# A change to a kernel

A Trainium2 kernel in Tile. Each change is traced through the code before it is run; then its result is given, and at the end why.

## The inputs

From the reference program:

~~~python
D_MODEL = 1024
BATCH = 1
SEQ = 256
DEPTH = 1
HEAD_DIM = 64
N_HEADS = D_MODEL // HEAD_DIM
N_HEADS_SB = N_HEADS // 2
N_HEADS_DIL = N_HEADS - N_HEADS_SB
D_SB = N_HEADS_SB * HEAD_DIM
D_DIL = N_HEADS_DIL * HEAD_DIM
DIL_PATTERNS = ((128, 1), (512, 4), (2048, 16))
BLOCK = 128
N_BUCKETS = 32
MAX_DISTANCE = 2048
N_EXPERTS = 16
N_GROUPS = 4
EXPERTS_PER_GROUP = N_EXPERTS // N_GROUPS
TOP_K = 2
D_FF_EXPERT = 1024
ALPHA = (2.0 * DEPTH) ** 0.25
BETA = (8.0 * DEPTH) ** -0.25
LN_EPS = 1e-5
NEG_INF = -1e30
kernel_name = "hymba_style_sb_dilated_grouped_moe_deepnorm"
_drawn_inputs = setup_inputs
def setup_inputs(seed: int = 0) -> dict:
    key = jax.random.key(seed)
    ks = jax.random.split(key, 20)
    f32 = jnp.float32
    d = D_MODEL
    s_in = d ** -0.5
    nrm = lambda k, shape: jax.random.normal(k, shape, f32)
    x = nrm(ks[0], (BATCH, SEQ, d))
    def qkv_cols(k, width):
        kq, kk, kv = jax.random.split(k, 3)
        return [nrm(kq, (DEPTH, d, width)) * s_in,
                nrm(kk, (DEPTH, d, width)) * s_in,
                nrm(kv, (DEPTH, d, width)) * (s_in * BETA)]
    w_in = jnp.concatenate(qkv_cols(ks[1], D_SB) + qkv_cols(ks[2], D_DIL), axis=-1)
    g_sb = 1.0 + 0.05 * nrm(ks[3], (DEPTH, D_SB))
    g_dil = 1.0 + 0.05 * nrm(ks[4], (DEPTH, D_DIL))
    w_out = nrm(ks[5], (DEPTH, d, d)) * (s_in * BETA)
    ln1_g = 1.0 + 0.05 * nrm(ks[6], (DEPTH, d))
    ln1_b = 0.02 * nrm(ks[7], (DEPTH, d))
    ln2_g = 1.0 + 0.05 * nrm(ks[8], (DEPTH, d))
    ln2_b = 0.02 * nrm(ks[9], (DEPTH, d))
    rel_bias = 0.5 * nrm(ks[10], (N_BUCKETS, N_HEADS_DIL))
    w_router = nrm(ks[11], (d, N_EXPERTS)) * s_in
    b_router = 0.01 * nrm(ks[12], (N_EXPERTS,))
    w_gate = nrm(ks[13], (DEPTH, N_EXPERTS, d, D_FF_EXPERT)) * s_in
    w_up = nrm(ks[14], (DEPTH, N_EXPERTS, d, D_FF_EXPERT)) * (s_in * BETA)
    w_down = nrm(ks[15], (DEPTH, N_EXPERTS, D_FF_EXPERT, d)) * (D_FF_EXPERT ** -0.5 * BETA)
    return {"x": x, "w_in": w_in, "g_sb": g_sb, "g_dil": g_dil, "w_out": w_out,
            "ln1_g": ln1_g, "ln1_b": ln1_b, "ln2_g": ln2_g, "ln2_b": ln2_b,
            "rel_bias": rel_bias, "w_router": w_router, "b_router": b_router,
            "w_gate": w_gate, "w_up": w_up, "w_down": w_down}
def setup_inputs(seed=0):
    import zlib
    import numpy as np
    out = dict(_drawn_inputs(seed))
    spreads = {}
    factors = {'ln2_b': 2.858, 'b_router': 6.426, 'g_sb': 2.72}
    for name, (base, spread) in spreads.items():
        noise = np.random.default_rng([zlib.crc32(name.encode()), seed]).standard_normal(out[name].shape)
        drawn = base * np.exp(spread * noise) if base else spread * noise
        out[name] = __import__('jax').numpy.asarray(drawn.astype(out[name].dtype))
    for name, factor in factors.items():
        out[name] = (out[name] * factor).astype(out[name].dtype)
    return out
~~~

## The kernel

This version passes the check below.

~~~python
import math
from collections import defaultdict
from contextlib import ExitStack
from functools import partial
import numpy as np
import concourse.bass as bass
import concourse.tile as tile
from concourse import bacc, bass_utils, mybir
from concourse.bass import ds
from concourse._compat import with_exitstack
F32 = mybir.dt.float32
I32 = mybir.dt.int32
AF = mybir.ActivationFunctionType
ALU = mybir.AluOpType
AX = mybir.AxisListType
D = 1024
T = 256
NT = T // 128
DH = 64
HG = 8
NP = HG // 2
NB = 32
MAX_DIST = 2048
PATTERNS = ((128, 1), (512, 4), (2048, 16))
E = 16
GRP = 4
EPG = E // GRP
FF = 1024
CAP = 64
ALPHA = 2.0 ** 0.25
LN_EPS = 1e-5
RMS_EPS = 1e-6
NEG = -1e30
C_ID, C_IOTA, C_EPS, C_N = 0, 128, 192, 194
R_EL, R_GW, R_LT, R_N = 0, 64, 80, 208
A_BD, A_MASK, A_REL, A_N = 0, 128, 512, 896
def constants():
    i = np.arange(128)
    c = np.zeros((128, C_N), np.float32)
    c[:, C_ID:C_ID + 128] = np.eye(128)
    c[:, C_IOTA:C_IOTA + CAP] = np.arange(1, CAP + 1)[None, :]
    c[:, C_EPS] = RMS_EPS
    c[:, C_EPS + 1] = LN_EPS
    r = np.zeros((128, R_N), np.float32)
    e = np.arange(EPG)
    r[:, R_EL:R_EL + 64] = np.tile((e[None, :] < e[:, None]).reshape(-1), GRP)[None, :]
    r[:, R_GW:R_GW + E] = np.repeat(np.arange(GRP, 0, -1), EPG)[None, :]
    r[:, R_LT:R_LT + 128] = i[:, None] < i[None, :]
    a = np.zeros((128, A_N), np.float32)
    a[:, A_BD:A_BD + 128] = (i[:, None] // DH == i[None, :] // DH) / DH
    strict = np.where(i[None, :] < i[:, None], 0.0, NEG)
    a[:, A_MASK:A_MASK + 384] = np.concatenate([strict, np.zeros((128, 128)), strict], 1)
    rel = a[:, A_REL:]
    d = 255 - np.arange(384)
    dp = np.maximum(d, 0)
    exact = NB // 2
    large = exact + (np.log(np.maximum(dp, 1).astype(np.float32) / np.float32(exact))
                     / np.float32(math.log(MAX_DIST / exact)) * (NB - exact)).astype(np.int32)
    bucket = np.where(dp < exact, dp, np.minimum(large, NB - 1))
    rel[bucket, np.arange(384)] = 1.0
    n = sum(((d >= 0) & (d <= w) & (d % r_ == 0)).astype(np.int32) for w, r_ in PATTERNS)
    rel[NB] = np.where(n > 0, np.log(np.maximum(n, 1).astype(np.float64)), NEG)
    return c, r, a
EARLY = 18
LATE = 3
ONCE = 2
W_IN, W_OUT = 12, 4
ALONE, PAIRED = 2, 96
FIRST = 8
LATER = 40
CUT = 128
PIECES = ((4, 4, 4, 4, 4), (4, 4, 4, 4, 2))
LAG = 3
BANKS = {"mm": 3, "z": 2, "tr": 1, "om": 2}
SPARE = 6
@with_exitstack
def trunk(ctx: ExitStack, tc: tile.TileContext, x, w_in, g_sb, g_dil, w_out, ln1_g, ln1_b, ln2_g, ln2_b,
          rel_bias, w_router, b_router, w_gate, w_up, w_down, cst_d, rou_d, att_d, out):
    nc = tc.nc
    x, out = x[0], out[0]
    w_in, w_out = w_in[0], w_out[0]
    w_exp = [w_gate[0], w_up[0], w_down[0]]
    def pool(stack, name, bufs=1, **kw):
        return stack.enter_context(tc.tile_pool(name=name, bufs=bufs, reuse_waits="tile", **kw))
    base = pool(ctx, "base")
    dram = pool(ctx, "dram", space=bass.MemoryType.DRAM)
    ps = pool(ctx, "ps", space=bass.MemoryType.PSUM)
    def bank(name):
        return ps.tile([128, 512], F32, name=name, bufs=BANKS[name])
    def follow(i, after, reason):
        tc.add_manual_dep(i.ins, after.ins.name, mybir.DependencyInfo(mybir.DependencyClass.NoSync,
                                                                      mybir.DependencyReason.DATA), reason=reason)
    late = []
    def slot(i):
        p = base if i < EARLY or i == EARLY + LATE else late[0]
        return p.tile([128, 2, D], F32, name=f"s{i}")
    OT, YS = EARLY + LATE, EARLY + LATE + 1
    def load_win(i, col, parts=(4, 4), between={}):
        src = w_in[:, col:col + 512].rearrange("(j p) f -> p j f", j=8)
        halves = [slot(2 * i + h).rearrange("p a b -> p (a b)").rearrange("p (j f) -> p j f", j=4) for h in range(2)]
        j = 0
        for n in parts:
            if j in between:
                between[j]()
            nc.sync.dma_start(halves[j // 4][:, j % 4:j % 4 + n], src[:, j:j + n])
            j += n
        return lambda j: halves[j // 4][:, j % 4]
    def warm(p, a, n, after=None):
        for i in range(n):
            i = nc.tensor.matmul(p[:, 0:128], a, a, start=True, stop=True)
            if after:
                follow(i, after, "in the wait that comes next")
    xs = base.tile([128, NT, D], F32, name="xs")
    cst = base.tile([128, C_N], F32, name="cst")
    def load_x(t, c):
        nc.sync.dma_start(xs[:, t, c * 512:(c + 1) * 512], x[t * 128:(t + 1) * 128, c * 512:(c + 1) * 512])
    load_x(0, 0)
    nc.scalar.dma_start(cst, cst_d)
    nc.scalar.preload_act_table_set("natural_log_exp_and_others")
    c_vs = load_win(0, 1024, (1, 1, 2, 2, 2), {2: lambda: load_x(0, 1)})
    load_x(1, 0)
    load_x(1, 1)
    ident = cst[:, C_ID:C_ID + 128]
    iota = cst[:, C_IOTA:C_IOTA + CAP]
    eps_rms = cst[:, C_EPS:C_EPS + 1]
    eps_ln = cst[:, C_EPS + 1:C_EPS + 2]
    ln_col = base.tile([128, 2, 8], F32, name="ln_col")
    ln1 = base.tile([128, 2, D], F32, name="ln1")
    pos1 = base.tile([128, NT, E], F32, name="pos1")
    gate = base.tile([128, NT, E], F32, name="gate")
    gate_ov = base.tile([128, NT, E], F32, name="gate_ov")
    cnt_i = base.tile([128, E], I32, name="cnt_i")
    most_i = base.tile([128, 1], I32, name="most_i")
    def picked(pair, t):
        pick = late[0].tile([128, 2, CAP], F32, name=f"pick{t}", bufs=1)
        i = nc.vector.tensor_tensor(pick, iota[:, None, :].to_broadcast([128, 2, CAP]),
                                    pos1[:, t, 2 * pair:2 * pair + 2][:, :, None].to_broadcast([128, 2, CAP]),
                                    op=ALU.is_equal)
        if pair:
            follow(i, turned[-1], "the pair before has been gathered")
        return pick.rearrange("p a b -> p (a b)")
    def gather(xp, t):
        pick = picked(0, t)
        for j in range(8):
            nc.tensor.matmul(xp[j // 4][:, j % 4 * 128:(j % 4 + 1) * 128], xs[:, t, j::8], pick,
                             start=t == 0 and j % 4 == 0, stop=t == NT - 1 and j % 4 == 3, skip_group_check=True)
    def turned_back(dst, src, j):
        return nc.vector.tensor_scalar(dst, src, ln_col[:, 0, j:j + 1], ln_col[:, 1, j:j + 1],
                                       op0=ALU.mult, op1=ALU.add)
    turned = []
    def by_model():
        return late[0].tile([128, 8, 128], F32, name="xg", bufs=1)
    def gathered(xp):
        xg = by_model()
        for j in range(8):
            turned.append(turned_back(xg[:, j], xp[j // 4][:, j % 4 * 128:(j % 4 + 1) * 128], j))
        return xg
    seq = [(e, m, j) for e in range(E) for m in range(3) for j in range(8)]
    starts = [*range(0, ALONE, 2), *range(ALONE + 1, PAIRED, 2), *range(PAIRED, len(seq), 2)]
    todo = [seq[n:n + 1 if n == PAIRED - 1 else n + 2] for n in starts]
    todo[-16:] = todo[-12:-4] + [[(e, 2, 2 * q)] for q in range(4) for e in (E - 2, E - 1)]
    order, rest = [], []
    ring = {}
    def source(e, m):
        return w_exp[m][e].rearrange("(p j) f -> p j f", j=8)
    def load_columns(s, e, q):
        s = s.rearrange("p a b -> p (a b)").rearrange("p (j f) -> p j f", j=8)
        src = source(e, 2)[:, :, q * 256:(q + 1) * 256]
        def part(s, src, lo, hi, n):
            for j in range(0, 8, n):
                nc.sync.dma_start(s[:, j:j + n, lo:hi], src[:, j:j + n, lo:hi])
        split = 256 - CUT if q == 3 else 256
        part(s, src, 0, split, PIECES[e - E][q])
        if e == E - 2:
            rest.append((s, src))
        elif split < 256:
            part(*rest[-1], split, 256, PIECES[0][4])
            part(s, src, split, 256, PIECES[1][4])
        return s
    def load(g, i, s=None):
        s = slot(i) if s is None else s
        e, m, j = g[0]
        if e >= E - 2 and m == 2:
            ring[e, j // 2] = load_columns(s, e, j // 2)
            return
        if len(g) == 2 and g[1] == (e, m, j + 1):
            nc.sync.dma_start(s, source(e, m)[:, j:j + 2])
        else:
            for a, (e, m, j) in enumerate(g):
                nc.sync.dma_start(s[:, a], source(e, m)[:, j])
        for a, row in enumerate(g):
            ring[row] = s[:, a], i if a == len(g) - 1 else None
    def load_next(i):
        if todo:
            load(todo.pop(0), i)
        else:
            order.append(i)
    def taken(row, refill=True):
        i = ring.pop(row)[1]
        if refill and i is not None and i < EARLY + LATE:
            load_next(i)
        return i
    def widened(p, row, xg, i):
        w = ring[row][0].rearrange("p (q c r) -> p c q r", c=2, r=4)
        j = row[2]
        for c in range(2):
            nc.tensor.matmul(p[c * CAP:(c + 1) * CAP], xg[:, j, i * CAP:(i + 1) * CAP], w[:, c],
                             start=j == 0, stop=j == 7)
    def ln_rows(dst, g, b):
        for i, v in enumerate((g, b)):
            nc.scalar.dma_start(dst[0:1, i], v)
            nc.gpsimd.partition_broadcast(dst[:, i], dst[0:1, i])
    with ExitStack() as mix:
        p_o = pool(mix, "p_o", side="right")
        oT = slot(OT).rearrange("p a b -> p (a b)").rearrange("p (n t) -> p n t", n=2 * NP)
        rou = p_o.tile([128, R_N], F32, name="rou")
        wr = p_o.tile([128, 8, E], F32, name="wr")
        br = p_o.tile([128, E], F32, name="br")
        g_row = p_o.tile([3 * HG, 128], F32, name="g_row")
        gT = p_o.tile([128, 3 * HG], F32, name="gT")
        ones = p_o.tile([128, 128], F32, name="ones")
        nc.vector.memset(ones, 1.0)
        warm(bank("tr"), ones, 6)
        with ExitStack() as att:
            sb = pool(att, "p_x", side="right")
            wk = pool(att, "att", 2)
            xT = sb.tile([128, 8, T], F32, name="xT")
            ac = wk.tile([128, A_N], F32, name="ac", bufs=1)
            nc.sync.dma_start(ac, att_d)
            nc.sync.dma_start(g_row[0:4], g_sb.rearrange("o (t p) -> (o t) p", p=128))
            nc.sync.dma_start(g_row[4:8], g_dil.rearrange("o (t p) -> (o t) p", p=128))
            nc.sync.dma_start(g_row[8:16], ln1_g.rearrange("o (t p) -> (o t) p", p=128))
            nc.sync.dma_start(g_row[16:24], ln1_b.rearrange("o (t p) -> (o t) p", p=128))
            rb = wk.tile([128, HG], F32, name="rb", bufs=1)
            nc.gpsimd.memset(rb, 0.0)
            nc.gpsimd.memset(rb[32:33], 1.0)
            nc.sync.dma_start(rb[0:NB], rel_bias)
            c_qs, c_ks = [load_win(i, c) for i, c in ((1, 0), (2, 512))]
            nc.sync.dma_start(wr, w_router.rearrange("(j p) e -> p j e", p=128))
            nc.sync.dma_start(br, bass.AP(tensor=b_router.tensor, offset=b_router.offset, ap=[[0, 128], [1, E]]))
            nc.sync.dma_start(ln_col[:, 0], ln1_g.rearrange("o (p j) -> (o p) j", j=8))
            nc.sync.dma_start(ln_col[:, 1], ln1_b.rearrange("o (p j) -> (o p) j", j=8))
            nc.sync.dma_start(rou, rou_d)
            ln_rows(ln1, ln1_g, ln1_b)
            nc.vector.tensor_scalar(ln1[:, 1], ln1[:, 1], ALPHA, None, op0=ALU.mult)
            c_vd, c_qd, c_kd = [load_win(i, c) for i, c in ((3, 2560), (4, 1536), (5, 2048))]
            wo = []
            for k in range(W_OUT):
                s = slot(W_IN + k)
                nc.sync.dma_start(s, w_out[k * 256:(k + 1) * 256].rearrange("(k p) d -> p k d", p=128))
                wo.append(s)
            def turn_x(t, j4):
                p = bank("mm")
                for j in range(4):
                    d = (j4 * 4 + j) * 128
                    i = nc.tensor.transpose(p[:, j * 128:(j + 1) * 128], xs[:, t, d:d + 128], ident)
                if t == j4 == 0:
                    warm(bank("tr"), ones, 3, i)
                dst = xT[:, j4 * 4:j4 * 4 + 4, t * 128:(t + 1) * 128]
                nc.any.tensor_copy(dst, p.rearrange("p (j k) -> p j k", j=4))
            turns = {(0, 0): (0, 0), (0, 2): (0, 1), (0, 7): (1, 0), (1, 2): (1, 1)}
            def values(w):
                v = sb.tile([128, NT, 512], F32, name="vv", bufs=2)
                for t in range(NT):
                    p = bank("mm")
                    for j in range(8):
                        if w is c_vs and (t, j) in turns:
                            turn_x(*turns[t, j])
                        nc.tensor.matmul(p, xT[:, j, t * 128:(t + 1) * 128], w(j), start=j == 0, stop=j == 7)
                    nc.any.tensor_copy(v[:, t], p)
                return v
            def keyed(w, i, name, scale, back=False):
                p = bank("mm")
                for j in range(8):
                    nc.tensor.matmul(p[:, 0:T], w(j)[:, i * 128:(i + 1) * 128], xT[:, j], start=j == 0, stop=j == 7)
                r = wk.tile([128, T], F32, name=name)
                if scale:
                    src = p[:, 0:T].rearrange("p (t q) -> p t q", t=NT)
                    nc.scalar.activation(r.rearrange("p (t q) -> p t q", t=NT), src[:, :, ::-1] if back else src,
                                         AF.Copy, scale=DH ** -0.5)
                else:
                    nc.vector.tensor_copy(r, p[:, 0:T])
                return r
            def logits(q, k):
                zs = [bank("z")[:, 0:384] for hh in range(2)]
                for lo, hi, kn in ((0, 128, 128), (128, 384, 256)):
                    for hh in range(2):
                        r = slice(hh * DH, (hh + 1) * DH)
                        t = lo // 128
                        nc.tensor.matmul(zs[hh][:, lo:hi], q[r, t * 128:(t + 1) * 128], k[r, 0:kn],
                                         start=True, stop=True)
                return zs
            def transposed(a, back=False):
                p = bank("tr")[:, 0:384]
                for b in range(3):
                    nc.tensor.transpose(p[:, b * 128:(b + 1) * 128], a[:, b * 128:(b + 1) * 128], ident)
                r = wk.tile([128, 384], F32, name="aT")
                src = p.rearrange("p (b q) -> p b q", b=3)
                nc.any.tensor_copy(r.rearrange("p (b q) -> p b q", b=3), src[:, :, ::-1] if back else src)
                return r
            def stick(z):
                zm = wk.tile([128, 384], F32, name="zm")
                nc.vector.tensor_tensor(zm, z, ac[:, A_MASK:A_MASK + 384], op=ALU.add)
                l = wk.tile([128, 384], F32, name="l")
                nc.vector.scalar_tensor_tensor(l, zm, -1.0, zm, op0=ALU.mult, op1=ALU.min)
                nc.scalar.activation(l, l, AF.Exp)
                nc.scalar.activation(l, l, AF.Ln, bias=1.0)
                nc.vector.scalar_tensor_tensor(l, zm, 0.0, l, op0=ALU.max, op1=ALU.add)
                s = wk.tile([128, 384], F32, name="s")
                for lo, hi in ((0, 128), (128, 384)):
                    nc.vector.tensor_tensor_scan(s[:, lo:hi][:, ::-1], l[:, lo:hi][:, ::-1],
                                                 zero.to_broadcast([128, hi - lo]), 0.0, op0=ALU.add, op1=ALU.add)
                nc.vector.tensor_tensor(s, zm, s, op=ALU.subtract)
                nc.scalar.activation(s, s, AF.Exp)
                return transposed(s)
            vec_d = dram.tile([HG, 384], F32, name="vec_d")
            def bias_vector():
                pvec = bank("mm")
                nc.tensor.matmul(pvec[0:HG, 0:384], rb, ac[:, A_REL:A_REL + 384], start=True, stop=True)
                vec = wk.tile([HG, 384], F32, name="vec", bufs=1)
                nc.scalar.copy(vec, pvec[0:HG, 0:384])
                nc.gpsimd.dma_start(vec_d, vec)
                pg = bank("mm")
                nc.tensor.transpose(pg[:, 0:3 * HG], g_row, ident[0:3 * HG, 0:3 * HG])
                nc.vector.tensor_copy(gT, pg[:, 0:3 * HG])
            def bias(h):
                f = wk.tile([128, 256], F32, name="f")
                nc.gpsimd.dma_start(f, bass.AP(tensor=vec_d.tensor, offset=vec_d.offset + h * 384,
                                               ap=[[1, 128], [1, 256]]))
                return f
            def dilated(z, f):
                st = wk.tile([128, 6], F32, name="st")
                l = wk.tile([128, 384], F32, name="l")
                s = wk.tile([128, 384], F32, name="s")
                spans = ((0, 128), (128, 384))
                for t, (lo, hi) in enumerate(spans):
                    nc.vector.tensor_tensor_reduce(l[:, lo:hi], z[:, lo:hi], f[:, 256 - (hi - lo):], 1.0, -3e38,
                                                   ALU.add, ALU.max, st[:, t:t + 1])
                nc.vector.tensor_scalar(st[:, 0:2], st[:, 0:2], -1.0, None, op0=ALU.mult)
                for t, (lo, hi) in enumerate(spans):
                    nc.scalar.activation(s[:, lo:hi], l[:, lo:hi], AF.Exp, bias=st[:, t:t + 1],
                                         accum_out=st[:, 2 + t:3 + t])
                nc.vector.reciprocal(st[:, 4:6], st[:, 2:4])
                for t, (lo, hi) in enumerate(spans):
                    nc.vector.tensor_scalar(s[:, lo:hi], s[:, lo:hi], st[:, 4 + t:5 + t], None, op0=ALU.mult)
                return transposed(s, True)
            zero = wk.tile([128, 1], F32, name="zero", bufs=1)
            nc.gpsimd.memset(zero, 0.0)
            def group(w_q, w_k, w_v, dil):
                v = values(w_v)
                for i in range(NP):
                    if not dil and i == 0:
                        bias_vector()
                    q = keyed(w_q, i, "q", True, dil)
                    k = keyed(w_k, i, "k", False)
                    fs = [bias(2 * i + hh) for hh in range(2)] if dil else None
                    zs = logits(q, k)
                    o = bank("om")
                    for hh in range(2):
                        h = 2 * i + hh
                        a = dilated(zs[hh], fs[hh]) if dil else stick(zs[hh])
                        c = slice(h * DH, (h + 1) * DH)
                        r = slice(hh * DH, (hh + 1) * DH)
                        nc.tensor.matmul(o[r, 0:T], v[:, 0, c], a[:, 0:256], start=True, stop=False)
                        nc.tensor.matmul(o[r, 128:T], v[:, 1, c], a[:, 256:384], start=False, stop=True)
                    sq = wk.tile([128, T], F32, name="sq", bufs=1)
                    nc.scalar.activation(sq, o[:, 0:T], AF.Square)
                    m = bank("om")
                    nc.tensor.matmul(m[:, 0:T], ac[:, A_BD:A_BD + 128], sq, start=True, stop=True)
                    rs = wk.tile([128, T], F32, name="rs", bufs=1)
                    nc.scalar.activation(rs, m[:, 0:T], AF.Ln, bias=eps_rms)
                    nc.scalar.activation(rs, rs, AF.Exp, scale=-0.5)
                    n = i + (NP if dil else 0)
                    nc.vector.scalar_tensor_tensor(oT[:, n], o[:, 0:T], gT[:, n:n + 1], rs, op0=ALU.mult, op1=ALU.mult)
            group(c_qs, c_ks, c_vs, False)
            group(c_qd, c_kd, c_vd, True)
        late.append(pool(ctx, "late"))
        first = [todo.pop(FIRST) for _ in range(ONCE)]
        for i in range(W_IN + W_OUT, EARLY):
            load_next(i)
        for i in range(W_IN):
            load_next(i)
        load(first[0], YS)
        for i in range(LATE):
            load_next(EARLY + i)
        wk = pool(mix, "post", 2, side="right")
        load(seq[ALONE:ALONE + 1], None, wk.tile([128, 1, D], F32, name="one", bufs=1))
        wg = wk.tile([128, 8, E], F32, name="wg", bufs=1)
        sums = wk.tile([128, 2, E], F32, name="sums", bufs=1)
        for i, w in enumerate((wg, wr)):
            nc.vector.tensor_tensor(w, wr, gT[:, HG * (i + 1):HG * (i + 2)][:, :, None].to_broadcast([128, 8, E]),
                                    op=ALU.mult)
            nc.vector.tensor_reduce(sums[:, i], w.rearrange("p j e -> p e j"), axis=AX.X, op=ALU.add)
        lp = bank("om")
        nc.tensor.matmul(lp[:, 0:2 * E], ones, sums.rearrange("p a e -> p (a e)"), start=True, stop=True)
        nc.vector.tensor_copy(sums[:, 0], lp[:, 0:E])
        nc.vector.tensor_tensor(sums[:, 1], br, lp[:, E:2 * E], op=ALU.add)
        parts = [[(0, 512), (512, 1024)], [(0, 512), (512, 896), (896, 1024)]]
        pr = [[bank("z" if lo > 512 * (1 - t) else "mm") for lo, hi in parts[t]] for t in range(NT)]
        def project(t, n, ks):
            lo, hi = parts[t][n]
            for k in ks:
                nc.tensor.matmul(pr[t][n][:, 0:hi - lo], oT[:, k, t * 128:(t + 1) * 128],
                                 wo[k // 2][:, k % 2, lo:hi], start=k == 0, stop=k == 7)
        def small(name, *shape):
            return wk.tile([128, *shape], F32, name=name)
        for t in range(NT):
            for n in range(len(parts[t])):
                project(t, n, range(0, 4))
        for i in range(W_OUT // 2):
            load_next(W_IN + i)
        hots = small("hot", NT, E)
        for t in range(NT):
            st = wk.tile([128, 3, 6], F32, name="bst")
            mv = wk.tile([128, 4], F32, name="mv")
            nT = by_model()
            lp = bank("om")
            def land(n):
                s = xs[:, t, slice(*parts[t][n])]
                nc.vector.scalar_tensor_tensor(s, s, ALPHA, pr[t][n][:, 0:parts[t][n][1] - parts[t][n][0]],
                                               op0=ALU.mult, op1=ALU.add)
                nc.vector.bn_stats(st[:, n], s)
            def turn(n, p):
                lo, hi = parts[t][n]
                for j in range(lo, hi, 128):
                    nc.tensor.transpose(p[:, j - lo:j - lo + 128], xs[:, t, j:j + 128], ident)
                nc.scalar.copy(nT[:, lo // 128:hi // 128], p[:, 0:hi - lo].rearrange("p (j c) -> p j c", c=128))
            def route(n):
                for j in range(parts[t][n][0] // 128, parts[t][n][1] // 128):
                    nc.tensor.matmul(lp[:, 0:E], nT[:, j], wg[:, j], start=j == 0, stop=j == 7)
            last = len(parts[t]) - 1
            for n in range(last):
                project(t, n, range(4, 8))
            land(0)
            turn(0, bank("tr"))
            project(t, last, range(4, 8))
            for n in range(1, last + 1):
                land(n)
                turn(n, bank("z" if n < last else "tr"))
            for n in range(last + 1):
                route(n)
            if t == NT - 1:
                load(first[1], OT)
                for i in range(W_OUT // 2, W_OUT):
                    load_next(W_IN + i)
            nc.vector.bn_aggr(mv[:, 0:2], st[:, 0:len(parts[t])].rearrange("p a b -> p (a b)"))
            rs = mv[:, 2:3]
            nc.scalar.activation(rs, mv[:, 1:2], AF.Ln, bias=eps_ln)
            nc.scalar.activation(rs, rs, AF.Exp, scale=-0.5)
            nc.vector.scalar_tensor_tensor(mv[:, 3:4], mv[:, 0:1], -1.0, rs, op0=ALU.mult, op1=ALU.mult)
            z = small("lg", E)
            p = small("p", E)
            st = small("rst", 5)
            nc.vector.scalar_tensor_tensor(z, sums[:, 0], mv[:, 3:4], sums[:, 1], op0=ALU.mult, op1=ALU.add)
            nc.vector.scalar_tensor_tensor(z, lp[:, 0:E], rs, z, op0=ALU.mult, op1=ALU.add)
            nc.vector.tensor_reduce(st[:, 0:1], z, axis=AX.X, op=ALU.max, negate=True)
            last_exp = nc.scalar.activation(p, z, AF.Exp, bias=st[:, 0:1])
            nc.scalar.activation(xs[:, t], xs[:, t], AF.Identity, scale=rs, bias=mv[:, 3:4])
            pe = p.rearrange("p (g e) -> p g e", g=GRP)
            ze = z.rearrange("p (g e) -> p g e", g=GRP)
            other = ze[:, :, None, :].to_broadcast([128, GRP, EPG, EPG])
            own = ze[:, :, :, None].to_broadcast([128, GRP, EPG, EPG])
            cmp = small("cmp", E, 2, EPG)
            ties = cmp[:, :, 1].rearrange("p (g a) b -> p g a b", g=GRP)
            before = rou[:, R_EL:R_EL + 64].rearrange("p (g a b) -> p g a b", g=GRP, a=EPG)
            nc.vector.tensor_tensor(ties, other, own, op=ALU.is_equal)
            nc.vector.tensor_tensor(cmp[:, :, 0].rearrange("p (g a) b -> p g a b", g=GRP), other, own, op=ALU.is_gt)
            nc.vector.tensor_tensor(ties, ties, before, op=ALU.mult)
            rank = small("rank", GRP, EPG)
            nc.vector.tensor_reduce(rank.rearrange("p g e -> p (g e)"), cmp.rearrange("p e a b -> p e (a b)"),
                                    axis=AX.X, op=ALU.add)
            top = small("top", GRP, EPG)
            nc.vector.scalar_tensor_tensor(top, rank, 1.5, pe, op0=ALU.is_lt, op1=ALU.mult)
            two = small("two", E)
            nc.vector.tensor_scalar(two, rank.rearrange("p g e -> p (g e)"), 1.5, None, op0=ALU.is_lt)
            gs = small("gs", 2, GRP)
            nc.vector.tensor_reduce(gs[:, 0], top, axis=AX.X, op=ALU.add)
            nc.vector.tensor_reduce(st[:, 1:2], gs[:, 0], axis=AX.X, op=ALU.max)
            nc.vector.scalar_tensor_tensor(gs[:, 1], gs[:, 0], st[:, 1:2], rou[:, R_GW:R_GW + E:EPG],
                                           op0=ALU.is_ge, op1=ALU.mult)
            nc.vector.tensor_reduce(st[:, 2:3], gs[:, 1], axis=AX.X, op=ALU.max)
            hot = hots[:, t]
            nc.vector.scalar_tensor_tensor(hot, rou[:, R_GW:R_GW + E], st[:, 2:3], two,
                                           op0=ALU.is_equal, op1=ALU.mult)
            pp = bank("om")
            for b in range(t):
                nc.tensor.matmul(pp[:, 0:E], ones, hots[:, b], start=b == 0, stop=False)
            nc.tensor.matmul(pp[:, 0:E], rou[:, R_LT:R_LT + 128], hot, start=t == 0, stop=True)
            nc.vector.scalar_tensor_tensor(pos1[:, t], pp[:, 0:E], 1.0, hot, op0=ALU.add, op1=ALU.mult)
            if t == 0:
                xp = [bank("mm") for j4 in range(2)]
            if t:
                gather(xp, t)
            with tc.high_priority(offset=-LATER):
                if not t:
                    gather(xp, t)
                nc.vector.scalar_tensor_tensor(gate[:, t], p, 1.0, hot, op0=ALU.mult, op1=ALU.mult,
                                               accum_out=st[:, 3:4])
                nc.vector.reciprocal(st[:, 4:5], st[:, 3:4])
                nc.vector.tensor_scalar(gate[:, t], gate[:, t], st[:, 4:5], None, op0=ALU.mult)
                nc.vector.scalar_tensor_tensor(gate_ov[:, t], pos1[:, t], CAP + 0.5, gate[:, t],
                                               op0=ALU.is_gt, op1=ALU.mult)
        xg = gathered(xp)
        with tc.high_priority(offset=-LATER):
            pp = bank("om")
            for t in range(NT):
                nc.tensor.matmul(pp[:, 0:E], ones, hots[:, t], start=t == 0, stop=t == NT - 1)
            nc.vector.tensor_copy(cnt_i, pp[:, 0:E])
            mostf = small("mostf", 1)
            nc.vector.tensor_reduce(mostf, pp[:, 0:E], axis=AX.X, op=ALU.max)
            nc.vector.tensor_copy(most_i, mostf)
            warm(bank("z"), ident, 5)
        gate0 = bank("mm")
        for row in seq[:ALONE + 1]:
            widened(gate0, row, xg, 0)
            taken(row)
    wk = pool(ctx, "exp", side="right")
    def table(name, after):
        follow(nc.scalar.preload_act_table_set(name), after, "one function set after another")
    table("silu_and_others", last_exp)
    most = nc.values_load(most_i[0:1, 0:1], min_val=0, max_val=T)
    held, fin = [], []
    acc = ys2 = last_silu = None
    toks = [slice(t * 128, (t + 1) * 128) for t in range(NT)]
    def quarters(v, c):
        return v.rearrange("p (h c f) -> p c h f", h=2, c=2)[:, c]
    def both(p):
        return p.rearrange("p (h f) -> p h f", h=2)
    class Gather:
        def __init__(self, pair):
            self.pair = pair
            self.pick = [None] * NT
            self.xp = [None, None]
            self.xt = [None, None]
            self.xg = None
        def rows(self, c, t):
            if self.pick[t] is None:
                self.pick[t] = picked(self.pair, t)
            if not t:
                self.xp[c] = bank("z")
            nc.tensor.matmul(self.xp[c], self.pick[t], xs[:, t, c * 512:(c + 1) * 512], start=t == 0, stop=t == NT - 1)
            if t == NT - 1:
                nc.scalar.copy(ys2[:, 1, c * 512:(c + 1) * 512], self.xp[c])
        def turn(self, h):
            if not h:
                self.xg = by_model()
            p = bank("z")
            for j in range(4 * h, 4 * h + 4):
                nc.tensor.transpose(p[:, j % 4 * 128:(j % 4 + 1) * 128], ys2[:, 1, j::8], ident)
            for j in range(4 * h, 4 * h + 4):
                turned.append(turned_back(self.xg[:, j], p[:, j % 4 * 128:(j % 4 + 1) * 128], j))
    backs = {}
    def put_back(pair):
        p = bank("z")
        for t in range(NT):
            wp = wk.tile([128, 2, CAP], F32, name=f"wp{t}", bufs=1)
            for i in range(2):
                e = 2 * pair + i
                nc.vector.tensor_scalar(wp[:, i], iota, pos1[:, t, e:e + 1], gate[:, t, e:e + 1],
                                        op0=ALU.is_equal, op1=ALU.mult)
            nc.tensor.transpose(p[:, t * 128:(t + 1) * 128], wp.rearrange("p a b -> p (a b)"), ident)
        backs[pair] = wk.tile([128, T], F32, name="back", bufs=1)
        nc.any.tensor_copy(backs[pair], p[:, 0:T])
    def spread(pair, t, c):
        p = bank("om")
        nc.tensor.matmul(p, backs[pair][:, toks[t]], ys2[:, 0, c * 512:(c + 1) * 512], start=True, stop=True)
        a = acc[:, t, c * 512:(c + 1) * 512]
        nc.vector.tensor_tensor(a, a, p, op=ALU.add)
    def residual():
        nonlocal acc
        acc = slot(OT)
        for t in range(NT):
            nc.vector.scalar_tensor_tensor(acc[:, t], xs[:, t], ALPHA, ln1[:, 0], op0=ALU.mult, op1=ALU.mult)
            nc.gpsimd.tensor_tensor(acc[:, t], acc[:, t], ln1[:, 1], op=ALU.add)
    def settle(t, c):
        if not c:
            fin.append([bank(("om", "z")[t]) for _ in range(2)])
        nc.tensor.matmul(both(fin[t][c]), ident, quarters(acc[:, t], c), start=True, stop=False,
                         skip_group_check=True)
    def expert(e, xg, others):
        nonlocal last_silu, ys2
        i = e % 2
        def other(*place):
            for f in others.pop(place, ()):
                f()
        gu = []
        for m in range(2):
            p = gate0 if e == m == 0 else bank("mm")
            for j in range(ALONE + 1 if e == m == 0 else 0, 8):
                other("gu"[m], j)
                widened(p, (e, m, j), xg, i)
                hold = e == SPARE and m == 0 and j < 6
                s = taken((e, m, j), not hold)
                if hold and s is not None:
                    held.append(s)
            gu.append(p)
        h = wk.tile([128, 512], F32, name="h", bufs=1)
        last_silu = nc.scalar.activation(h, gu[0], AF.Silu)
        other("t", 0)
        p = bank("mm")
        hT = wk.tile([128, 4, 2, CAP], F32, name="hT", bufs=2)
        for rs in (range(0, 2), range(2, 4)):
            a, b = (v.rearrange("p (q r) -> p q r", r=4)[:, :, rs[0]:rs[0] + 2] for v in (h, gu[1]))
            nc.vector.tensor_tensor(a, a, b, op=ALU.mult)
            for r in rs:
                nc.tensor.transpose(p[:, r * 128:(r + 1) * 128], h[:, r::4], ident)
            nc.scalar.copy(hT[:, rs[0]:rs[0] + 2].rearrange("p r c s -> p (r c s)"),
                           p[:, rs[0] * 128:rs[0] * 128 + 256])
        if e < E - 2:
            y = bank("tr")
            for j in range(8):
                other("d", j)
                w = ring[e, 2, j][0]
                for c in range(2):
                    nc.tensor.matmul(y[c * CAP:(c + 1) * CAP], hT[:, j % 4, j // 4], w[:, c * 512:(c + 1) * 512],
                                     start=j == 0, stop=j == 7)
                taken((e, 2, j))
            if e == 0:
                ys2 = slot(YS)
                residual()
            for c in range(2):
                nc.any.tensor_copy(ys2[i * CAP:(i + 1) * CAP, 0, c * 512:(c + 1) * 512], y[c * CAP:(c + 1) * CAP])
        assert not others, others
        return hT
    def pairs(first, end):
        nonlocal xg
        for pair in range(first, end):
            a, b = defaultdict(list), defaultdict(list)
            if pair > first:
                for n, (t, c) in enumerate((t, c) for t in range(NT) for c in range(2)):
                    a["g", 2 + n].append(partial(spread, pair - 1, t, c))
            a["u", 2].append(partial(put_back, pair))
            if pair < E // 2 - 1:
                nxt = Gather(pair + 1)
                if pair:
                    a["t", 0].append(partial(nxt.rows, 0, 0))
                else:
                    b["g", 4].append(partial(nxt.rows, 0, 0))
                b["u", 0].append(partial(nxt.rows, 0, 1))
                b["u", 4].append(partial(nxt.rows, 1, 0))
                b["t", 0].append(partial(nxt.rows, 1, 1))
                b["d", 3].append(partial(nxt.turn, 0))
                b["d", 4].append(partial(nxt.turn, 1))
            else:
                a["t", 0].append(partial(settle, 0, 0))
                b["g", 4].append(partial(settle, 0, 1))
                b["u", 0].append(partial(settle, 1, 0))
                b["t", 0].append(partial(settle, 1, 1))
            hTs = [expert(2 * pair + i, xg, o) for i, o in enumerate((a, b))]
            if pair < E // 2 - 1:
                xg = nxt.xg
        if end < E // 2:
            for t in range(NT):
                for c in range(2):
                    spread(end - 1, t, c)
        return hTs
    with tc.manual_schedule(engines={mybir.EngineType.PE}):
        pairs(0, SPARE // 2 + 1)
    overflow(tc, most, held, slot, bank, xs, ident, turned_back, cnt_i, gate_ov, w_exp, acc)
    for i in held:
        load_next(i)
    with tc.manual_schedule(engines={mybir.EngineType.PE}):
        hTs = pairs(SPARE // 2 + 1, E // 2)
    back = backs[E // 2 - 1]
    ln2, last = slot(order.pop(0)), slot(order.pop(0))
    ln_rows(ln2, ln2_g, ln2_b)
    table("natural_log_exp_and_others", last_silu)
    edges = [0, 256, 512, 768, D - CUT, D]
    chunks = list(zip(edges, edges[1:]))
    st = [wk.tile([128, len(chunks), 6], F32, name="bst", bufs=2) for t in range(NT)]
    def land(n, after):
        lo, hi = chunks[n]
        for t in range(NT):
            p = fin[t][lo // 256 % 2][:, lo // 512 * 256 + lo % 256:][:, 0:hi - lo]
            i = nc.tensor.matmul(p, back[:, toks[t]], last[:, 0, lo:hi], start=False, stop=True,
                                 skip_group_check=True)
            follow(i, after, "the rows are on their way meanwhile")
            nc.vector.bn_stats(st[t][:, n], p)
        return i
    for n, (lo, hi) in enumerate(chunks):
        y = bank("mm")[:, 0:hi - lo]
        for step in range(8 + LAG):
            for c, j in ((0, step), (1, step - LAG)):
                if not 0 <= j < 8:
                    continue
                w = ring[E - 2 + c, lo // 256][:, j, lo % 256:][:, 0:hi - lo]
                i = nc.tensor.matmul(y[c * CAP:(c + 1) * CAP], hTs[c][:, j % 4, j // 4], w, start=j == 0, stop=j == 7)
                if n and step == LAG and c == 0:
                    follow(i, landed, "the rows before land first")
            if n and step == LAG - 1:
                landed = land(n - 1, i)
        nc.scalar.copy(last[:, 0, lo:hi], y)
    land(len(chunks) - 1, i)
    mvs = [wk.tile([128, 4], F32, name="mv", bufs=2) for t in range(NT)]
    for mv, s in zip(mvs, st):
        stats = nc.vector.bn_aggr(mv[:, 0:2], s.rearrange("p a b -> p (a b)"))
        nc.scalar.activation(mv[:, 2:3], mv[:, 1:2], AF.Ln, bias=eps_ln)
        nc.scalar.activation(mv[:, 2:3], mv[:, 2:3], AF.Exp, scale=-0.5)
        nc.vector.scalar_tensor_tensor(mv[:, 3:4], mv[:, 0:1], -1.0, mv[:, 2:3], op0=ALU.mult, op1=ALU.mult)
    for t, c in ((0, 0), (1, 1), (0, 1), (1, 0)):
        s, g, b, o = (quarters(v, c) for v in (acc[:, t], ln2[:, 0], ln2[:, 1], out[toks[t]]))
        f = both(fin[t][c])
        mv = mvs[t]
        if t == c == 1:
            nc.scalar.activation(s, f, AF.Identity, scale=mv[:, 2:3], bias=mv[:, 3:4])
        for h in ((slice(0, 1), slice(1, 2)) if t else (slice(0, 2),)):
            if t == c == 1:
                nc.gpsimd.tensor_tensor(s[:, h], s[:, h], g[:, h], op=ALU.mult)
                nc.gpsimd.tensor_tensor(s[:, h], s[:, h], b[:, h], op=ALU.add)
            else:
                i = nc.vector.scalar_tensor_tensor(s[:, h], f[:, h], mv[:, 0:1], g[:, h],
                                                   op0=ALU.subtract, op1=ALU.mult)
                if t == c == 0:
                    follow(i, stats, "all deviations first")
                nc.vector.scalar_tensor_tensor(s[:, h], s[:, h], mv[:, 2:3], b[:, h], op0=ALU.mult, op1=ALU.add)
            (nc.scalar if t == c == 1 else nc.sync).dma_start(o[:, h], s[:, h])
def overflow(tc, most, slots, slot, bank, xs, ident, turned_back, cnt_i, gate_ov, w_exp, acc):
    nc = tc.nc
    with tc.If(most > CAP):
        xo = slot(slots[0]).rearrange("p a b -> p (a b)").rearrange("p (j t) -> p j t", j=8)
        wgu = slot(slots[1]).rearrange("p a b -> p (a b)").rearrange("p (m j f) -> p m j f", m=2, j=8)
        wd = slot(slots[2])
        for t in range(NT):
            for j in range(8):
                p = bank("z")
                nc.tensor.transpose(p[:, 0:128], xs[:, t, j::8], ident)
                turned_back(xo[:, j, t * 128:(t + 1) * 128], p[:, 0:128], j)
        with tc.For_i(0, E) as e:
            n = nc.values_load(cnt_i[0:1, ds(e, 1)], min_val=0, max_val=T)
            with tc.If(n > CAP):
                py = [[bank("om") for c in range(2)], [bank("tr"), bank("z")]]
                for f in range(8):
                    for m in range(2):
                        src = w_exp[m][ds(e, 1)].rearrange("o (p j) f -> p (o j) f", j=8)
                        nc.gpsimd.dma_start(wgu[:, m], src[:, :, f * 128:(f + 1) * 128])
                    src = w_exp[2][ds(e, 1)].rearrange("o (k p) f -> p (o k) f", p=128)
                    nc.gpsimd.dma_start(wd[:, 0], src[:, f])
                    pgu = []
                    for m in range(2):
                        p = bank("mm")[:, 0:T]
                        for j in range(8):
                            nc.tensor.matmul(p, wgu[:, m, j], xo[:, j], start=j == 0, stop=j == 7)
                        pgu.append(p)
                    hT = wd[:, 1, 0:T]
                    nc.scalar.activation(hT, pgu[0], AF.Silu)
                    nc.vector.tensor_tensor(hT, hT, pgu[1], op=ALU.mult)
                    for t in range(NT):
                        for c in range(2):
                            nc.tensor.matmul(py[t][c], hT[:, t * 128:(t + 1) * 128], wd[:, 0, c * 512:(c + 1) * 512],
                                             start=f == 0, stop=f == 7)
                for t in range(NT):
                    for c in range(2):
                        a = acc[:, t, c * 512:(c + 1) * 512]
                        nc.vector.scalar_tensor_tensor(a, py[t][c], gate_ov[:, t, ds(e, 1)], a,
                                                       op0=ALU.mult, op1=ALU.add)
_INS = ["x", "w_in", "g_sb", "g_dil", "w_out", "ln1_g", "ln1_b", "ln2_g", "ln2_b", "rel_bias", "w_router",
        "b_router", "w_gate", "w_up", "w_down"]
def kernel(**inputs):
    nc = bacc.Bacc("TRN2", target_bir_lowering=False, num_devices=1, dynamic_dma_scratch_size=4096)
    arrays, args = {}, []
    data = [(n, np.ascontiguousarray(inputs[n])) for n in _INS] + list(zip(("cst", "rou", "att"), constants()))
    for name, a in data:
        arrays[f"in_{name}_dram"] = a
        args.append(nc.dram_tensor(f"in_{name}_dram", a.shape, mybir.dt.from_np(a.dtype), kind="ExternalInput").ap())
    args.append(nc.dram_tensor("out_0_dram", (1, T, D), F32, kind="ExternalOutput").ap())
    with tile.TileContext(nc) as tc:
        trunk(tc, *args)
    r = bass_utils.run_bass_kernel_spmd(nc, [arrays], core_ids=[0])
    return r.results[0]["out_0_dram"]
~~~

## The check

Each version is built for the chip and then run in the instruction-level simulator with its race detector on. The run must end, and the outputs must be finite and agree with the reference within bounds. A version can fail by a data race, a semaphore race, a deadlock, NaN or inf, wrong values, a read of memory that it has not written, or a refusal by the build. The simulator fills memory that was never written with NaN and refuses most reads of bytes that still belong to an earlier tile. Tile gives a tile its slot at its first write; tiles of one tag take their slots in the order in which the code first writes them, while other ready work may be reordered; a deadlock over slots is found when the kernel is built.

## Change 1, to the kernel above

~~~diff
--- before.py
+++ after.py
@@ -597,15 +597,15 @@
         h = wk.tile([128, 512], F32, name="h", bufs=1)
         last_silu = nc.scalar.activation(h, gu[0], AF.Silu)
         other("t", 0)
-        p = bank("mm")
         hT = wk.tile([128, 4, 2, CAP], F32, name="hT", bufs=2)
-        for rs in (range(0, 2), range(2, 4)):
+        for rs, p in ((range(0, 2), bank("mm")), (range(2, 4), bank("om" if e < E - 2 else "tr"))):
             a, b = (v.rearrange("p (q r) -> p q r", r=4)[:, :, rs[0]:rs[0] + 2] for v in (h, gu[1]))
             nc.vector.tensor_tensor(a, a, b, op=ALU.mult)
             for r in rs:
                 nc.tensor.transpose(p[:, r * 128:(r + 1) * 128], h[:, r::4], ident)
             nc.scalar.copy(hT[:, rs[0]:rs[0] + 2].rearrange("p r c s -> p (r c s)"),
                            p[:, rs[0] * 128:rs[0] * 128 + 256])
+        other("t", 1)
         if e < E - 2:
             y = bank("tr")
             for j in range(8):
@@ -627,25 +627,17 @@
         for pair in range(first, end):
             a, b = defaultdict(list), defaultdict(list)
             if pair > first:
-                for n, (t, c) in enumerate((t, c) for t in range(NT) for c in range(2)):
-                    a["g", 2 + n].append(partial(spread, pair - 1, t, c))
-            a["u", 2].append(partial(put_back, pair))
+                a["g", 2] = [partial(spread, pair - 1, t, c) for t in range(NT) for c in range(2)]
             if pair < E // 2 - 1:
                 nxt = Gather(pair + 1)
-                if pair:
-                    a["t", 0].append(partial(nxt.rows, 0, 0))
-                else:
-                    b["g", 4].append(partial(nxt.rows, 0, 0))
-                b["u", 0].append(partial(nxt.rows, 0, 1))
-                b["u", 4].append(partial(nxt.rows, 1, 0))
-                b["t", 0].append(partial(nxt.rows, 1, 1))
-                b["d", 3].append(partial(nxt.turn, 0))
-                b["d", 4].append(partial(nxt.turn, 1))
+                rows = [partial(nxt.rows, c, t) for c in range(2) for t in range(NT)]
+                b["d", 4] = [partial(nxt.turn, h) for h in range(2)]
             else:
-                a["t", 0].append(partial(settle, 0, 0))
-                b["g", 4].append(partial(settle, 0, 1))
-                b["u", 0].append(partial(settle, 1, 0))
-                b["t", 0].append(partial(settle, 1, 1))
+                rows = [partial(settle, t, c) for t in range(NT) for c in range(2)]
+            places = [a["t", 0], a["t", 1], b["t", 0], b["t", 1]]
+            places[0].append(partial(put_back, pair))
+            for place, f in zip(places if pair else [places[2]] * 2 + [places[3]] * 2, rows):
+                place.append(f)
             hTs = [expert(2 * pair + i, xg, o) for i, o in enumerate((a, b))]
             if pair < E // 2 - 1:
                 xg = nxt.xg
~~~

### Trace

1. The diff, hunk by hunk.
 - `expert`: the second pair of h transposes moves from the shared `mm` bank to its own bank, tag `om` for e < 14 and `tr` for e = 14, 15. A new hook `other("t", 1)` follows the transposes.
 - `pairs`, spread: the four `spread` calls move from `("g", 2..5)` to `a["g", 2]`.
 - `pairs`, put_back: it moves from `("u", 2)` to `a["t", 0]`.
 - `pairs`, gather and settle: `rows` and `settle` are spread over a/b `t` hooks. Both `turn` calls move to `b["d", 4]`. Tags touched: `mm`, `z`, `om`, `tr`, `pick0/1`, `wp0/1`, `back`, `xg`.

2. Do the new transpose banks line up with the copy? With rs = range(2, 4), transposes write `p[:, r * 128:(r + 1) * 128]` for r = 2, 3, so columns 256 to 511. The copy reads `p[:, rs[0] * 128:rs[0] * 128 + 256]`, again 256 to 511 of the same p. For range(0, 2) both use 0 to 255 of the `mm` tile. Every byte read is written under that name. A whole PSUM tile is 512 fp32, one bank, so no operand crosses a bank. The name p is not used later in `expert`.

3. Is any list left in `others`, tripping `assert not others`? Indexing the defaultdict creates `("t",0)` and `("t",1)` in both a and b, some empty. `others.pop(place, ())` removes each, as `other("t", 0)` and `other("t", 1)` run in every expert. `("g", 2)` is set only for pair > first, so e ≥ 2. There the m = 0 loop starts at 0 and reaches j = 2. `("d", 4)` is set only for pair < 7, where the `e < E - 2` branch runs j = 4. All are emptied.

4. Is `ys2` set before its first use? For pair 0 the list is `[places[2]] * 2 + [places[3]] * 2`. Thus rows(0,0) and rows(0,1) run at t0 of expert 1, and rows(1,0) and rows(1,1) at its t1. `ys2 = slot(YS)` is set at the end of e = 0. Put_back(0) runs in expert 0 at t0 but does not touch `ys2`. The special case for pair 0 is what makes this hold.

5. Tag `z`, two slots, with PE in written order.
 - Middle pair 3: at e = 6 t0, put_back writes one z tile and rows(0,0) another. At t1 rows(0,1) ends the second, whose reader is `nc.scalar.copy(ys2[:, 1, ...])`.
 - At e = 7, t0 starts xp[1] and t1 ends it. Then d4 takes two z tiles for `turn(0)` and `turn(1)`.
 - Could PE wait for a release that needs later PE work? Put_back's tile is freed by the copy into `backs`. That copy needs the old `back` slot, whose readers are the four spreads of `a["g", 2]`, earlier on PE. xp[0] stays open only between t0 and t1, where PE writes just the h transposes in `mm` and `om`. No z tile is asked for in that interval. The turn tiles are freed by `turned_back`, which needs the old `xg`. Its last readers are the gate and up matmuls of e = 7, before d4. No cycle exists.

6. Does an accumulation suffer from instructions in between? rows(0,0) has start=True and rows(0,1) has start=False. The Trainium skill's PSUM page states that a first matmul's clear covers the bank holding its output. The transposes between them lie in `mm` and `om`, while xp[0] is a live z tile with its own bank. The sum stays intact.

7. Tag `om`, two slots, now also used from e = 0.
 - Before expert 0, the `pp` tiles and `lp` are read by vector work that depends on earlier matmuls. Their releases do not need the expert's PE work. The lower priority of the count block only delays them.
 - At e = 2 j = 2, spread(0) is called four times on two slots. The third matmul waits for the first `nc.vector.tensor_tensor(a, a, p, op=ALU.add)`, which needs only the first spread's matmul, `acc` and its bank. PE is therefore released.
 - The h transposes then take an `om` slot, freed by the scalar copy into hT.

8. Is fin the collision? At e = 14, spread(6) finishes with `om` at g2. At t0, put_back(7) uses z and settle(0,0) takes an `om` tile; at t1 settle(0,1) takes the other. Both stay live until `land` has added the last rows and the final passes have read them. An h transpose in `om` at e = 15 would then never get a slot. The line `bank("om" if e < E - 2 else "tr")` sends both e = 14 and e = 15 to `tr`. The `tr` slot was last y of e = 13, freed by its two copies. At e = 15 it is freed by e = 14's scalar copy. No y is allocated in `tr` for those experts, so this closes.

9. fin[1] takes both z slots at e = 15: settle(1,0) at t0, settle(1,1) at t1. The earlier z user is put_back(7), freed by its copy at e = 14. Nothing asks for z afterwards: the tail uses `mm` and fin. Each settle has start=True in its own bank, and `land` later adds with start=False, with no matmul between in those banks.

10. Are the values ordered? Spread(pair-1) at g2 reads `backs[pair - 1]` before put_back(pair) overwrites the single buffer, and reads `ys2[:, 0]` before expert a's end writes it. settle reads `acc` after spread(6). At the split, `pairs(0, 4)` ends with spread(3) and `pairs(4, 8)` has no spread for pair 4, so none is lost or doubled. Tile tracks these accesses and emits the waits.

11. Tags `pick0/1`: picked(pair+1, t) is first written at rows(0,t) and read again by rows(1,t). The former tile's last readers were, from pair 1 on, the preceding pair's expert b at t0/t1, and for pair 0 the matmuls of `gather`, all earlier on PE. The `follow` edge points to `turned[-1]`, created by `gathered` or the preceding pair's `turn`, both earlier. `turn` at d4 reads `ys2[:, 1]` after both scalar copies, so the bytes are written first.

12. Tag `mm`, three slots: gu[0], gu[1] and the first transpose tile, the same count per expert as before. The next expert's gate waits on Silu, and its up matmul on the vector multiplies; neither needs later PE work. In e = 0, gate0 plus the two `xp` tiles fill three, and `turned_back` frees `xp`.

13. Weighing. No shape, value or slot fault follows from the lines. The riskiest new access is the second transpose bank once fin occupies both `om` slots; the `tr` choice for e ≥ 14 closes it. The next is z held between t0 and t1, with no z request in between. The forecast is a pass; the residue is an unforeseen slot cycle at build time.

Verdict before the run: it passes the check (chance of passing: 90 in 100).

### Result

The version passed the check. It also gave the right result on a Trainium2 chip.

## Why change 1 passed

A near version deadlocked:

~~~text
DeadlockException: Deadlock detected!
Tile om_3252 (needed by I-3258, InstMatmult from kernel.py::605) is waiting for a slot of tag 'om' (without tag= or offset=, a tile's tag is its name) of pool 'ps' (bufs=2); all of that tag's slots are held by om_3196, om_3197.
Tile mm_3334 (needed by I-3335, InstMatmult from kernel.py::679) is waiting for a slot of tag 'mm' (without tag= or offset=, a tile's tag is its name) of pool 'ps' (bufs=3); all of that tag's slots are held by mm_3272, mm_3290, mm_3312.
If the tiles on a line above must be live at the same time, raise bufs= for their tag or give some of them another tag.
  line 758, in kernel: with tile.TileContext(nc) as tc:
~~~

From that version to this one:

~~~diff
--- before.py
+++ after.py
@@ -599,5 +599,5 @@
         other("t", 0)
         hT = wk.tile([128, 4, 2, CAP], F32, name="hT", bufs=2)
-        for rs, p in ((range(0, 2), bank("mm")), (range(2, 4), bank("om"))):
+        for rs, p in ((range(0, 2), bank("mm")), (range(2, 4), bank("om" if e < E - 2 else "tr"))):
             a, b = (v.rearrange("p (q r) -> p q r", r=4)[:, :, rs[0]:rs[0] + 2] for v in (h, gu[1]))
             nc.vector.tensor_tensor(a, a, b, op=ALU.mult)
~~~

The rule is in the message: a tile waits while every slot of its tag is held, and `om` has two. `fin.append([bank(("om", "z")[t]) for _ in range(2)])` makes two `om` tiles at `settle(0, 0)`. Their first writes come at "t", 0 and "t", 1 of e = 14. They stay live until `land` adds the last pair's rows and the final passes read them, after e = 15.

In the near version the second h transposes of e = 15 also ask for `om`. The message fits: `om_3252` is needed at line 605, which is the h transpose, and waits while `om_3196` and `om_3197` hold both slots. Their consecutive ids are those of the list in `settle(0, 0)`, so they are `fin[0]`; its second tile is first written after the transposes of e = 14, so the waiter is the transpose of e = 15. Without it `hT` is incomplete, and `land` needs the `y` products built from `hT`. The three held `mm` tiles are likely the first three `y` chunks, spaced 18 and 22 ids as the tail loop gives; a consequence.

`bank("om" if e < E - 2 else "tr")` breaks the cycle. No `y` is made in `tr` for e = 14 and 15, so that slot is free after the copies of e = 13, and e = 14's own scalar copy frees it for e = 15. Before the change, both halves shared one `mm` tile.

The trace in hindsight. The forecast was right. Step 8 decided it: it counted both `om` slots as held by `fin[0]` after "t", 1 of e = 14 and named the starved transpose of e = 15, which is what the near version's message shows.

Step 1 has a slip: of the two `turn` calls only `turn(0)` moves, from `("d", 3)`; `turn(1)` was at `b["d", 4]` already. Nothing later rests on it.

Step 10 has one ambiguous phrase, "has no spread for pair 4". It is true of the iteration of pair 4, which issues no spread, but not of `spread(4)`. What is missing in `pairs(4, 8)` is spread(3), done at the end of `pairs(0, 4)`; spread(4) does run, at `a["g", 2]` of pair 5. Its conclusion that none is lost stands.

Step 7's remark that lower priority "only delays them" rested on the unprinted scheduler. The pass settles that doubt and the slot-cycle doubt left in step 13 for this build; the chip run gave right values.

To carry over. When a PSUM tile is moved to another tag, list the tiles of that tag that live past the loop, with the point of their first writes, and check that the last trips still find a slot.
